# A change to a kernel

A Trainium2 kernel in Tile. Each change is traced through the code before it is run; then its result is given, and at the end why.

## The inputs

From the reference program:

~~~python
D_MODEL = 1024
BATCH = 1
SEQ = 512
DEPTH = 2
CHUNK = 64
MEM_LEN = 256
N_MIXERS = 2
N_A = (DEPTH + 1) // 2
N_B = DEPTH // 2
D_LRU = D_MODEL // 2
LRU_BLOCKS = 8
LRU_BLK = D_LRU // LRU_BLOCKS
CONV_WIDTH = 4
LRU_C = 8.0
FOX_HEADS = 8
FOX_HD = 64
FOX_WIDTH = FOX_HEADS * FOX_HD
Q_BLOCK = 128
XA_HEADS = 4
XA_HD = 128
XA_WIDTH = XA_HEADS * XA_HD
D_FF = 4 * D_MODEL
EPS = 1e-6
NEG_INF = -1e30
D_RWKV = D_MODEL // 2
HEAD_SIZE = 64
N_HEADS = D_RWKV // HEAD_SIZE
D_DECAY_LORA = max(32, int(round(1.8 * D_MODEL ** 0.5 / 32)) * 32)
D_AAA_LORA = max(32, int(round(1.8 * D_MODEL ** 0.5 / 32)) * 32)
D_MV_LORA = max(32, int(round(0.7 * D_MODEL ** 0.5 / 32)) * 32)
D_GATE_LORA = max(32, int(round(0.6 * D_MODEL ** 0.8 / 32)) * 32)
D_POOL = D_MODEL // 2
POOL_WINDOWS = (2, 4, 8, 16)
N_POOL_GROUPS = len(POOL_WINDOWS)
POOL_GROUP = D_POOL // N_POOL_GROUPS
D_FF_2 = ((8 * D_MODEL // 3 + 255) // 256) * 256
N_IN = N_SHIFT + D_POOL + 2 * D_MODEL
def setup_inputs(seed=0):
    out = dict(first_inputs(seed))
    for name, value in second_inputs(seed + 1).items():
        if name != "x":
            out[name + "_2"] = value
    return out
def setup_inputs(seed=0):
    import zlib
    import numpy as np
    out = dict(_drawn_inputs(seed))
    spreads = {}
    factors = {'norm_mem': 8.0,
     'xa_q_gain': 8.0,
     'xa_k_gain': 8.0,
     'b_rgate': 8.0,
     'b_igate': 8.0,
     'fox_q_gain': 8.0,
     'fox_k_gain': 8.0,
     'norm1_g_2': 3.423,
     'v_down_2': 5.148,
     'mu_v_2': 8.0,
     'w_up_2': 8.0,
     'a0_2': 8.0,
     'a_up_2': 3.713,
     'v0_2': 41.435,
     'v_up_2': 5.525,
     'k_k_2': 35.336,
     'k_a_2': 5.481,
     'r_k_2': 2.855,
     'lnx_g_2': 7.761,
     'lnx_b_2': 64.0,
     'pool_scale_2': 5.754,
     'norm2_g_2': 7.276}
    for name, (base, spread) in spreads.items():
        noise = np.random.default_rng([zlib.crc32(name.encode()), seed]).standard_normal(out[name].shape)
        drawn = base * np.exp(spread * noise) if base else spread * noise
        out[name] = __import__('jax').numpy.asarray(drawn.astype(out[name].dtype))
    for name, factor in factors.items():
        out[name] = (out[name] * factor).astype(out[name].dtype)
    return out
~~~

## The kernel

This version passes the check below. Parts that the changes do not touch are left out, as marked.

~~~python
import math
from contextlib import ExitStack, contextmanager
import concourse.bass as bass
import concourse.tile as tile
from concourse import mybir
from concourse._compat import with_exitstack
F32 = mybir.dt.float32
F32R = mybir.dt.float32r
BF16 = mybir.dt.bfloat16
I32 = mybir.dt.int32
I8 = mybir.dt.int8
AF = mybir.ActivationFunctionType
ALU = mybir.AluOpType
AX = mybir.AxisListType
PSUM = bass.MemoryType.PSUM
DRAM = bass.MemoryType.DRAM
P = 128
S = 512
D = 1024
KT = D // P
NTT = S // P
MEM = 256
FF = 4096
FF2 = 2816
EPS = 1e-6
EPS_GN = 64e-5
NEG = -1e30
# ... lines 28 to 43 left out
PARAMS, NPARAM = _param_layout()
CONSTS = dict(ident=(0, 128), tri=(128, 128), bones=(256, 128), rowm=(384, 2), invpos=(386, 16), m32=(402, 4))
CONSTS_B = dict(maskS=(0, 384), rst=(384, 512), identb=(896, 128), negb=(1024, 128))
class Net:
    def __init__(self, ctx, tc, aps):
# ... lines 49 to 51 left out
        self.const = ctx.enter_context(tc.tile_pool(name="const", bufs=1))
        self.keep = ctx.enter_context(tc.tile_pool(name="keep", bufs=1))
        self.kept = {"x": 8, "h": 16, "a": 16}
        self.kept.update(wst=3, w=4)
        self.pools, self.bufs = {}, {}
        self.params = self.const.tile([P, NPARAM], F32, tag="params", name="params")
        nc.sync.dma_start(out=self.params, in_=aps["params"])
        self.consts = self.const.tile([P, 406], F32, tag="consts", name="consts")
        for n, (o, w) in CONSTS.items():
            setattr(self, n, self.consts[:, o : o + w])
        self.smtag, self.ns = "sm", "ns"
        self.tail = self.mrs = None
        self.wpool = self.sqpool = False
        self.ones = self.const.tile([P, P], F32, tag="ones", name="ones")
        nc.vector.memset(self.ones, 1.0)
        self.ones_b = self.const.tile([P, 32], BF16, tag="ones_b", name="ones_b")
        nc.vector.memset(self.ones_b, 1.0)
    def nm(self, s):
        self.n += 1
        return f"{s}{self.n}"
    @contextmanager
    def stage(self, name, sbuf, psum):
        tc = self.tc
        with tc.tile_pool(name=name, bufs=1, reuse_waits="tile") as sp, \
             tc.tile_pool(name=name + "s", bufs=5, reuse_waits="tile") as self.sp, \
             tc.tile_pool(name=name + "p", bufs=1, space=PSUM, reuse_waits="tile") as pp:
            self.pools = {**{t: sp for t in sbuf}, **{t: pp for t in psum}}
            self.bufs = {**sbuf, **psum}
            self.wn = 0
            yield
    def t(self, tag, dt=F32, cols=512):
        while isinstance(self.bufs.get(tag), str):
            tag = self.bufs[tag]
        if tag in self.kept:
            return self.keep.tile([P, cols], dt, tag=tag, name=self.nm(tag), bufs=self.kept[tag])
        return self.pools[tag].tile([P, cols], dt, tag=tag, name=self.nm(tag), bufs=self.bufs[tag])
    def tr(self, tag):
        return self.t(tag, F32R)
    @contextmanager
    def smalls(self, tag):
        old, self.smtag = self.smtag, tag
        yield
        self.smtag = old
    def small(self, cols, name="sm", dt=F32, tag=None, bufs=None):
        tag = tag or self.smtag
        bufs = 4 if bufs is None and tag in ("hs", "ns") else bufs
        t = self.sp.tile([P, max(cols, 32)], dt, tag=tag, name=self.nm(name), bufs=bufs)
        return t[:, :cols]
    def par(self, name, k=None):
        o, w = PARAMS[name]
        if k is None:
            return self.params[:, o : o + w]
        return self.params[:, o + k : o + k + 1]
    def split_into(self, hi, lo, src, pool=False):
        self.nc.scalar.copy(hi, src)
        return (self.nc.gpsimd if pool else self.nc.vector).tensor_tensor(out=lo, in0=src, in1=hi.bitcast(F32), op=ALU.subtract)
    def split(self, src, tag):
        hi, lo = self.tr(tag), self.tr(tag)
        self.split_into(hi, lo, src)
        return hi, lo
    def gain_split(self, src, gain, hi, lo):
        nc = self.nc
        nc.scalar.activation(hi, src, AF.Copy, scale=gain)
        nc.vector.scalar_tensor_tensor(out=lo, in0=src, scalar=gain, in1=hi.bitcast(F32), op0=ALU.mult,
                                       op1=ALU.subtract)
    def wload(self, src, tag=None):
        n = src.shape[1]
        st = self.t("wst", F32, 1024)
        tags = ("w", "w", "wx", "wx") if "wx" in self.bufs else ("w",)
        if tag is None:
            tag = tags[self.wn % len(tags)]
            self.wn += 1
            hi, lo = self.t(tag, F32R, 1024), self.t(tag, F32R, 1024)
        else:
            hi, lo = self.tr(tag), self.tr(tag)
        self.nc.sync.dma_start(out=st[:, :n], in_=src)
        self.split_into(hi[:, :n], lo[:, :n], st[:, :n], self.wpool)
        return hi, lo
    def mm3(self, out, lhi, llo, rhi, rlo, start, stop):
        nc = self.nc
        nc.tensor.matmul(out, lhsT=lhi, rhs=rhi, start=start, stop=False)
        nc.tensor.matmul(out, lhsT=lhi, rhs=rlo, start=False, stop=False)
        self.last_mm = nc.tensor.matmul(out, lhsT=llo, rhs=rhi, start=False, stop=stop)
    def dense(self, blocks, rhs, evac):
        nk = len(rhs)
        for i, b in enumerate(blocks):
            whi, wlo = self.wload(b)
            ps = self.t("mm")
            for k in range(nk):
                c = slice(k * P, (k + 1) * P)
                self.mm3(ps, whi[:, c], wlo[:, c], rhs[k][0], rhs[k][1], k == 0, k == nk - 1)
            evac(i, ps)
    def dense_tok(self, blocks, lhs, ntt, evac):
        ws = [self.wload(b) for b in blocks]
        nk = 2 * len(blocks)
        for tt in range(ntt):
            t = slice(tt * P, (tt + 1) * P)
            ps = self.t("mm")
            for k in range(nk):
                whi, wlo = ws[k // 2]
                c = slice(k % 2 * 512, k % 2 * 512 + 512)
                self.mm3(ps, lhs[k][0][:, t], lhs[k][1][:, t], whi[:, c], wlo[:, c], k == 0, k == nk - 1)
            evac(tt, ps)
    def rsqrt(self, src, n, scale=1.0, eps=0.0, floor=None):
        nc = self.nc
        m = self.small(n, "rm")
        if floor is None:
# ... lines 159 to 170 left out
        return y
    def mean_sq(self, acc, n, np_):
        ss = np_[:, 0:n]
        for tt in range(n):
            self.nc.tensor.matmul(ss[:, tt : tt + 1], lhsT=acc[:, tt * P : (tt + 1) * P], rhs=self.ones[:, 0:1],
                                  start=True, stop=True)
        return self.rsqrt(ss, n, 1.0 / D, EPS)
    def bcast(self, rs, n, out):
        for tt in range(n):
            self.nc.tensor.matmul(out[:, tt * P : (tt + 1) * P], lhsT=rs[:, tt : tt + 1].to_broadcast([P, P]),
                                  rhs=self.ident, start=True, stop=True)
    def add_sq(self, acc, x, first):
        nc = self.nc
        sq = acc if first else self.t("sq")[:, : x.shape[1]]
        nc.scalar.activation(sq, x, AF.Square)
        if not first:
            (nc.gpsimd if self.sqpool else nc.vector).tensor_tensor(out=acc, in0=acc, in1=sq, op=ALU.add)
    def boundary(self, gain, shift=None, tag="h", out=None):
        nc = self.nc
        tail, self.tail = self.tail, None
        h = None if out else [(self.tr(tag), self.tr(tag)) for _ in range(KT)]
        held = {}
        for half in range(2):
            cols = slice(half * 256, half * 256 + 256)
            order = list(range(KT))
            nw = tail["spare"] if tail else 0
            if half and tail:
                nres = (4 if "wx" in self.bufs else 2) + nw
                order = order[KT - nres :] + order[: KT - nres]
            for n, j in enumerate(order):
                if tail:
                    if half and n < nres:
                        whi, wlo = held[j]
                    else:
                        whi, wlo = held[j] = self.wload(tail["blocks"][j], "a" if j < nw else None)
                    ps = self.t("mm")[:, :256]
                    nk = len(tail["rhs"])
                    for k, (rhi, rlo) in enumerate(tail["rhs"]):
                        c = slice(k * P, (k + 1) * P)
                        self.mm3(ps, whi[:, c], wlo[:, c], rhi[:, cols], rlo[:, cols], k == 0, k == nk - 1)
                    self.add_x(j, ps, tail["gain"], cols)
                if n == 0:
                    acc = self.t("acc")[:, :256]
                self.add_sq(acc, self.x[j][:, cols], n == 0)
            np_ = self.t("np")
            with self.smalls(self.ns):
                rs = self.mean_sq(acc, 2, np_)
            bc = np_[:, 256:]
            self.bcast(rs, 2, bc)
            for k, x in enumerate(self.x):
                t = self.t("hn")[:, :256]
                nc.vector.scalar_tensor_tensor(out=t, in0=x[:, cols], scalar=gain[:, k : k + 1], in1=bc, op0=ALU.mult,
                                               op1=ALU.mult)
                if out:
                    out(k, cols, t)
                    continue
                hi, lo = h[k][0][:, cols], h[k][1][:, cols]
                if shift is None:
                    self.last = self.split_into(hi, lo, t)
                else:
                    sh = shift[:, k : k + 1]
                    nc.scalar.activation(hi, t, AF.Identity, bias=sh)
                    self.last = nc.vector.scalar_tensor_tensor(out=lo, in0=t, scalar=sh, in1=hi.bitcast(F32), op0=ALU.add,
                                                   op1=ALU.subtract)
        return h
    def dense_first(self, blocks, rhs, evac, tags, ws=None):
        nk = len(rhs)
        ws = [self.wload(b) for b in blocks] if ws is None else ws
        pss = [self.t(tags[i]) for i in range(len(blocks))]
        for half in range(2):
            cols = slice(half * 256, half * 256 + 256)
            for w, ps in zip(ws, pss):
                for k in range(nk):
                    c = slice(k * P, (k + 1) * P)
                    whi, wlo = w
                    if isinstance(w, list):
                        (whi, wlo), c = w[k // 4], slice(k % 4 * P, k % 4 * P + P)
                    self.mm3(ps[:, cols], whi[:, c], wlo[:, c], rhs[k][0][:, cols], rhs[k][1][:, cols], k == 0,
                             k == nk - 1)
        for i, ps in enumerate(pss):
            evac(i, ps)
    def add_x(self, j, ps, gain=None, cols=slice(0, S)):
        nc = self.nc
        x = self.x[j][:, cols]
        if gain is None:
            nc.vector.tensor_tensor(out=x, in0=ps, in1=x, op=ALU.add)
        else:
            nc.vector.scalar_tensor_tensor(out=x, in0=ps, scalar=gain[:, j : j + 1], in1=x, op0=ALU.mult, op1=ALU.add)
    def mlp1(self, l):
        nc = self.nc
        self.sqpool = True
        with self.stage(f"m{l}", dict(WMLP, acc=2, sq=2, hn=3, t=2, ast=3, ada=2, adp=6), dict(np=1, mm=7)):
            h = self.boundary(self.par(f"norm_mlp{l}"))
            for g in range(4):
                act = []
                def evac(i, ps):
                    t = self.t("t")
                    nc.scalar.activation(t, ps, AF.Relu)
                    hi, lo = self.tr("a"), self.tr("a")
                    nc.scalar.activation(hi, t, AF.Square)
                    nc.vector.tensor_tensor(out=t, in0=t, in1=t, op=ALU.mult)
                    nc.vector.tensor_tensor(out=lo, in0=t, in1=hi.bitcast(F32), op=ALU.subtract)
                    act.append((hi, lo))
                w = self.a["w_mlp_in"][l, g * 8 : g * 8 + 8]
                if g == 0:
                    self.dense_first([w[i] for i in range(4)], h, evac, ["mm"] * 4)
                for i in range(4 if g == 0 else 0, 8):
                    self.dense([w[i]], h, evac)
                    if i in (2, 6) and g:
                        self.ada_piece(l, 3 * g + i // 4)
                    if i in (4, 6) and not g:
                        with self.tc.issue_after(self.last.ins):
                            self.ada_piece(l, i // 4 - 1 if i == 4 else 1)
                if g == 3:
                    self.ada_piece(l, 11)
                    self.tail = dict(blocks=[self.a["w_mlp_out"][l, g, j] for j in range(8)], rhs=act, gain=None, spare=0)
                    break
                for j in range(8):
                    self.dense([self.a["w_mlp_out"][l, g, j]], act, lambda _, ps: self.add_x(j, ps))
                    if j == 2:
                        self.ada_piece(l, 3 * g + 2)
    def head_norm(self, src, H, hd, tag, scale=None):
        nc = self.nc
        raw = self.t("raw")
        if scale is None:
            nc.scalar.copy(raw, src)
        else:
            nc.scalar.activation(raw, src, AF.Copy, scale=scale)
        sq = self.t("hsq")
        nc.scalar.activation(sq, raw, AF.Square)
        with self.smalls("hs"):
            ss = self.small(H, "hss")
            nc.vector.tensor_reduce(out=ss, in_=sq.rearrange("p (h d) -> p h d", h=H), axis=AX.X, op=ALU.add)
            rs = self.rsqrt(ss, H, 1.0 / hd, EPS)
        t = self.t(tag)
        nc.vector.tensor_tensor(out=t.rearrange("p (h d) -> p h d", h=H), in0=raw.rearrange("p (h d) -> p h d", h=H),
                                in1=rs.unsqueeze(2).to_broadcast([P, H, hd]), op=ALU.mult)
        return t
    def transpose_cols(self, toks, c, tag="tp"):
        ps = self.t(tag)
        for tt, t in enumerate(toks):
            self.nc.tensor.transpose(ps[:, tt * P : (tt + 1) * P], t[:, c * P : (c + 1) * P], self.ident)
        return ps
    def mem_load(self, l):
        nc = self.nc
        g = self.par(f"norm_mem{l}")
        h, acc = [], None
        for k in range(0, KT, 2):
            t = self.t("mem")
            nc.sync.dma_start(out=t.rearrange("p (a m) -> p a m", a=2),
                              in_=self.a["memT"][k * P : (k + 2) * P, :].rearrange("(a p) m -> p a m", p=P))
            hi, lo = self.tr("mh"), self.tr("mh")
            for j in range(2):
                c = slice(j * MEM, (j + 1) * MEM)
                self.gain_split(t[:, c], g[:, k + j : k + j + 1], hi[:, c], lo[:, c])
                h.append((hi[:, c], lo[:, c]))
            if self.mrs is None:
                acc = acc if k else self.t("macc")
                self.add_sq(acc, t, k == 0)
        if self.mrs is None:
            np_ = self.t("np")
            nc.vector.tensor_tensor(out=acc[:, :MEM], in0=acc[:, :MEM], in1=acc[:, MEM:], op=ALU.add)
            self.mrs = self.const.tile([P, 2], F32, tag="mrs", name="mrs")
            with self.smalls(self.ns):
                nc.vector.tensor_copy(self.mrs, self.mean_sq(acc, 2, np_))
        return h
    def mem_kv(self, l, h):
        nc = self.nc
        kn, vt = [], []
        for n in range(2):
            pss = [self.t("mm") for _ in range(2)]
            for kb in range(4):
                whi, wlo = self.wload(self.a["w_mem_kv"][l, n, kb])
                for j in range(2):
                    k, c = 2 * kb + j, slice(j * 512, j * 512 + 512)
                    for tt in range(2):
                        t = slice(tt * P, (tt + 1) * P)
                        self.mm3(pss[tt], h[k][0][:, t], h[k][1][:, t], whi[:, c], wlo[:, c], k == 0, k == KT - 1)
            for tt in range(2):
                rs = self.mrs[:, tt : tt + 1]
                if n == 0:
                    kn.append(self.head_norm(pss[tt], 4, P, "mtn", rs))
                else:
                    v = self.t("vm")
                    nc.scalar.activation(v, pss[tt], AF.Copy, scale=rs)
                    vt.append(v)
        khi, klo = [self.tr("kv") for _ in range(2)], [self.tr("kv") for _ in range(2)]
        for hd in range(4):
            ps = self.transpose_cols(kn, hd)
            c = slice((hd % 2) * MEM, (hd % 2 + 1) * MEM)
            self.gain_split(ps[:, :MEM], self.par(f"xa_k{l}"), khi[hd // 2][:, c], klo[hd // 2][:, c])
        return khi, klo, vt
    def cross(self, l, qn, kv):
        nc = self.nc
        khi, klo, vt = kv
        g = self.small(1, "xg")
        nc.vector.tensor_scalar(out=g, in0=self.par(f"xa_q{l}"), scalar1=1.0 / math.sqrt(P), scalar2=None, op0=ALU.mult)
        q = []
        for hd in range(4):
            ps = self.transpose_cols(qn, hd)
            hi, lo = self.tr("qk"), self.tr("qk")
            self.gain_split(ps, g, hi, lo)
            q.append((hi, lo))
        os = []
        for tt in range(NTT):
            t = slice(tt * P, (tt + 1) * P)
            sums = self.small(4, "sums")
            pts = []
            for hp in range(2):
                sc = self.t("sc")
                for j in range(2):
                    hd = 2 * hp + j
                    c = slice(j * MEM, (j + 1) * MEM)
                    self.mm3(sc[:, c], q[hd][0][:, t], q[hd][1][:, t], khi[hp][:, c], klo[hp][:, c], True, True)
                nm = self.small(2, "nm")
                nc.vector.tensor_reduce(out=nm, in_=sc.rearrange("p (h m) -> p h m", h=2), axis=AX.X, op=ALU.max,
                                        negate=True)
                pr = self.t("pr")
                for j in range(2):
                    c = slice(j * MEM, (j + 1) * MEM)
                    nc.scalar.activation(pr[:, c], sc[:, c], AF.Exp, bias=nm[:, j : j + 1],
                                         accum_out=sums[:, 2 * hp + j : 2 * hp + j + 1])
                pt = self.t("pt")
                for b in range(4):
                    c = slice(b * P, (b + 1) * P)
                    nc.tensor.transpose(pt[:, c], pr[:, c], self.ident)
                prt = self.t("prt")
                nc.vector.tensor_copy(prt, pt)
                pts.append(prt)
            po = self.t("po")
            for hd in range(4):
                c = slice(hd * P, (hd + 1) * P)
                for mt in range(2):
                    b = 2 * (hd % 2) + mt
                    nc.tensor.matmul(po[:, c], lhsT=pts[hd // 2][:, b * P : (b + 1) * P], rhs=vt[mt][:, c],
                                     start=mt == 0, stop=mt == 1)
            rinv = self.small(4, "rinv")
            nc.vector.reciprocal(rinv, sums)
            o = self.t("os")
            nc.vector.tensor_tensor(out=o.rearrange("p (h d) -> p h d", h=4), in0=po.rearrange("p (h d) -> p h d", h=4),
                                    in1=rinv.unsqueeze(2).to_broadcast([P, 4, P]), op=ALU.mult)
            os.append(o)
        return self.feat(os)
    def feat(self, os):
        o = [(self.tr("a"), self.tr("a")) for _ in range(4)]
        for half in range(2):
            cols = slice(half * 256, half * 256 + 256)
            for i in range(4):
                ps = self.t(("tp", "sc")[i % 2])[:, :256]
                for tt in range(2):
                    self.nc.tensor.transpose(ps[:, tt * P : (tt + 1) * P], os[2 * half + tt][:, i * P : (i + 1) * P],
                                             self.ident)
                self.split_into(o[i][0][:, cols], o[i][1][:, cols], ps)
        return o
    def w_out(self, l, ymix, ymem):
        w = self.a["w_out"]
        self.dense([w[l, j][:, :512] for j in range(8)], ymix, self.add_x)
        self.tail = dict(blocks=[w[l, j][:, 512:] for j in range(8)], rhs=ymem, gain=None, spare=4)
    def softplus_neg(self, src, n):
        nc = self.nc
# ... lines 431 to 449 left out
    def rglru(self, l):
        nc = self.nc
        with self.stage("rg", dict(WTOK, tmp=4, acc=1, macc="raw", sq="tmp", raw=2, hsq="raw", r="tmp", g="tmp", th="tmp",
                                   sb="tmp", tn=4, mem="tn", mtn="tn", mh="qk", qk=8, kv=4, vm="a", wr="a", us=4, z=4,
                                   os="z", sa=4, pr=2, prt=2, bc="acc"),
                        dict(mm=2, tp=2, np="tp", sc=2, pt=1, po=1)):
            self.rglru_body(l)
    def rglru_body(self, l):
# ... lines 458 to 507 left out
        for i in range(4):
# ... lines 509 to 519 left out
            zs.append(z)
        self.wpool = True
        kv = self.mem_kv(l, mh)
        qn = []
# ... lines 524 to 531 left out
        for i in range(4):
# ... lines 533 to 535 left out
            nc.vector.tensor_tensor_scan(out=us[i], data0=zs[i], data1=b, initial=0.0, op0=ALU.mult, op1=ALU.add)
        self.wpool = False
        ymix = []
        def evac_g(i, ps):
            g = self.t("g")
            nc.vector.tensor_tensor(out=g, in0=ps, in1=bc, op=ALU.mult)
            nc.scalar.activation(g, g, AF.Gelu_apprx_tanh)
            nc.vector.tensor_tensor(out=g, in0=g, in1=us[i], op=ALU.mult)
            ymix.append(self.split(g, "a"))
        ymem = self.cross(l, qn, kv)
        self.dense([self.a["w_in_a_g"][i] for i in range(4)], h, evac_g)
        self.w_out(l, ymix, ymem)
    def fox(self, l):
        self.sqpool = False
        with self.stage("fx", dict(WTOK, tmp=3, acc="tmp", sq="tmp", hn="tmp", raw="tmp", hsq="tmp", ct="tmp", tn=4,
                                   mem="tn", mtn="tn", mh="a", macc="tmp", qk=16, kv=4, vm="a", crow=1, clhs=2, pr=2, prt=2, os=4),
                        dict(np="tp", mm=2, tp=1, sc=3, pt=1, po=1)):
            self.fox_body(l)
    def fox_body(self, l):
        nc = self.nc
        h = self.boundary(self.par(f"norm_mix{l}"))
        cb = self.small(256, "cb", BF16, "cb", 1)
        st = self.t("clhs")
        nc.sync.dma_start(out=st[:, :256], in_=self.a["consts_b"][:, 896:1152])
        nc.gpsimd.tensor_copy(cb, st[:, :256])
        identb, negb = cb[:, :P], cb[:, P:]
        tokw = self.a["w_in_b_tok"]
        wf, wfs = self.t("clhs"), self.tr("clhs")
        wfh, wfl = wfs[:, 0:64], wfs[:, 64:128]
        nc.sync.dma_start(out=wf[:, :64], in_=self.a["w_f"])
        self.split_into(wfh, wfl, wf[:, :64])
        gq = self.small(1, "gq", tag="gq", bufs=1)
        nc.vector.tensor_scalar(out=gq, in0=self.par("fox_q"), scalar1=0.125, scalar2=None, op0=ALU.mult)
        qk = []
        def project(n, gain):
            tn = []
            self.dense_tok([tokw[n, kb] for kb in range(4)], h, NTT,
                           lambda tt, ps: tn.append(self.head_norm(ps, 8, 64, "tn")))
            lst = []
            for i in range(4):
                hi, lo = self.tr("qk"), self.tr("qk")
                self.gain_split(self.transpose_cols(tn, i), gain, hi, lo)
                lst.append((hi, lo))
            qk.append(lst)
# ... lines 580 to 602 left out
        clo = self.small(32, "clo")
        nc.vector.tensor_tensor(out=clo, in0=pc[:, :32], in1=chi.bitcast(F32), op=ALU.subtract)
        cvs = [c.rearrange("p (t h) -> p t h", h=8) for c in (chi.bitcast(F32), clo)]
        crow, clhs = None, []
# ... lines 607 to 628 left out
        def evac_v(tt, ps):
            v = self.t("a")
            nc.scalar.copy(v, ps)
            vt.append(v)
        self.dense_tok([tokw[2, kb] for kb in range(4)], h, NTT, evac_v)
        os = []
        for qb in range(NTT):
            t = slice(qb * P, (qb + 1) * P)
# ... lines 637 to 640 left out
            for hd in range(8):
                i, r = hd // 2, slice((hd % 2) * 64, (hd % 2) * 64 + 64)
                r32 = slice(hd % 4 * 32, hd % 4 * 32 + 32)
                sc = self.t("sc")
                self.mm3(sc[:, :nn], q[i][0][r, t], q[i][1][r, t], k[i][0][r, :nn], k[i][1][r, :nn], True, False)
                nc.tensor.matmul(sc[:, :nn], lhsT=clhs[hd // 4][r32, t], rhs=crow[r32, :nn], start=False, stop=False)
                nc.tensor.matmul(sc[:, t], lhsT=identb, rhs=negb, start=False, stop=True)
                nm = self.small(1, "fnm")
                nc.vector.tensor_reduce(out=nm, in_=sc[:, :nk], axis=AX.X, op=ALU.max, negate=True)
                pr = self.t("pr")
                nc.scalar.activation(pr[:, :nk], sc[:, :nk], AF.Exp, bias=nm, accum_out=sums[:, hd : hd + 1])
                pt = self.t("pt")
                for b in range(qb + 1):
                    c = slice(b * P, (b + 1) * P)
                    nc.tensor.transpose(pt[:, c], pr[:, c], self.ident)
                prt = self.t("prt")
                if hd % 2:
                    nc.scalar.copy(prt[:, :nk], pt[:, :nk])
                else:
                    nc.vector.tensor_copy(prt[:, :nk], pt[:, :nk])
                for b in range(qb + 1):
                    nc.tensor.matmul(po[:, hd * 64 : hd * 64 + 64], lhsT=prt[:, b * P : (b + 1) * P],
                                     rhs=vt[b][:, hd * 64 : hd * 64 + 64], start=b == 0, stop=b == qb)
            rinv = self.small(8, "frinv")
            nc.vector.reciprocal(rinv, sums)
            o = self.t("os")
            nc.vector.tensor_tensor(out=o.rearrange("p (h d) -> p h d", h=8),
                                    in0=po.rearrange("p (h d) -> p h d", h=8),
                                    in1=rinv.unsqueeze(2).to_broadcast([P, 8, 64]), op=ALU.mult)
            os.append(o)
        kv = self.mem_kv(l, self.mem_load(l))
        self.dense_tok([tokw[3, kb] for kb in range(4)], h, NTT,
                       lambda tt, ps: xqn.append(self.head_norm(ps, 4, P, "tn")))
        ymix = self.feat(os)
        ymem = self.cross(l, xqn, kv)
        self.w_out(l, ymix, ymem)
    def ada_setup(self):
        nc = self.nc
        self.cact = self.const.tile([P, 8], F32, tag="cact", name="cact")
        nc.scalar.activation(self.cact, self.par("c2"), AF.Silu)
        self.mod = [self.const.tile([P, 48], F32, tag=f"mod{l}", name=f"mod{l}") for l in range(2)]
    def ada_piece(self, l, q):
        nc = self.nc
        acc = self.t("ada")
        for kp in range(4):
            st = self.t("ast", F32, 1024)
            nc.sync.dma_start(out=st, in_=self.a["ada_w"][l, q, kp])
            for j in range(2):
                k = 2 * kp + j
                w = st[:, j * 512 : (j + 1) * 512]
                if k == 0:
                    nc.vector.tensor_scalar(out=acc, in0=w, scalar1=self.cact[:, 0:1], scalar2=None, op0=ALU.mult)
                else:
                    nc.vector.scalar_tensor_tensor(out=acc, in0=w, scalar=self.cact[:, k : k + 1], in1=acc,
                                                   op0=ALU.mult, op1=ALU.add)
        parts = [self.t("adp", BF16) for _ in range(3)]
        for n, p in enumerate(parts):
            nc.scalar.copy(p, acc)
            if n < 2:
                nc.vector.tensor_tensor(out=acc, in0=acc, in1=p, op=ALU.subtract)
        ps = self.t("np")
        for j in range(4):
            for n, p in enumerate(parts):
                nc.tensor.matmul(ps[:, j : j + 1], lhsT=p[:, j * P : (j + 1) * P], rhs=self.ones_b[:, 0:1],
                                 start=n == 0, stop=n == 2)
        c = slice(q * 4, q * 4 + 4)
        nc.vector.tensor_tensor(out=self.mod[l][:, c], in0=ps[:, :4], in1=self.par(f"ada_b{l}")[:, c], op=ALU.add)
    def mod_part(self, l, i):
        return self.mod[l][:, i * 8 : (i + 1) * 8]
    def mod_gain(self, l, i, g):
        t = self.small(8, "mg", tag="mg", bufs=2)
        self.nc.vector.scalar_tensor_tensor(out=t, in0=self.mod_part(l, i), scalar=1.0, in1=self.par(g), op0=ALU.add,
                                            op1=ALU.mult)
        return t
    def mlp2(self, l):
        nc = self.nc
        ht, at = ("a", "h") if l == 0 else ("h", "a")
        with self.stage(f"g{l}", dict(WMLP, acc=2, sq=2, hn=3, t=3), dict(np=1, mm=7)):
            h = self.boundary(self.mod_gain(l, 4, f"norm2_{l}"), self.mod_part(l, 3), ht)
            gt2 = self.mod_part(l, 5)
            gu = self.a["w_gu"]
            for g, (a, b) in enumerate(((0, 8), (8, 16), (16, 22))):
                act, box = [], []
                def evac(j, ps):
                    box.append(ps)
                    if len(box) == 2:
                        t = self.t("t")
                        nc.scalar.activation(t, box[0], AF.Silu)
                        nc.vector.tensor_tensor(out=t, in0=t, in1=box[1], op=ALU.mult)
                        act.append(self.split(t, at))
                        box.clear()
                if g == 0:
                    self.dense_first([gu[l, 0], gu[l, 22], gu[l, 1], gu[l, 23]], h, evac, ["mm"] * 4)
                for i in range(a if g else 2, b):
                    self.dense([gu[l, i], gu[l, 22 + i]], h, evac)
                wd = [self.a[f"w_down{g}"][l, j] for j in range(8)]
                if g == 2:
                    self.tail = dict(blocks=wd, rhs=act, gain=gt2, spare=0)
                else:
                    self.dense(wd, act, lambda j, ps: self.add_x(j, ps, gt2))
    def rwkv_consts(self):
        nc = self.nc
        self.maskS, self.rst = self.t("maskS", I8, 384), self.t("rst", BF16)
        for t, name in ((self.maskS, "maskS"), (self.rst, "rst")):
            o, n = CONSTS_B[name]
            st = self.t("E")
            nc.sync.dma_start(out=st[:, :n], in_=self.a["consts_b"][:, o : o + n])
            nc.gpsimd.tensor_copy(t, st[:, :n])
        self.xbuf = []
        for i in range(3):
            t = self.small(P, "xbuf", tag="xbuf", bufs=3)
            nc.gpsimd.memset(t, 0.0)
            self.xbuf.append(t)
        self.xn = 0
    def rwkv_scb(self):
        self.scbuf, self.d32 = [], []
        for n, tag, cols, lst in ((2, "d32", 256, self.d32), (2, "scb", 1536, self.scbuf)):
            for _ in range(n):
                t = self.t(tag, F32, cols)
                self.nc.gpsimd.memset(t, 0.0)
                lst.append(t.rearrange("p (c t) -> p c t", c=4))
    def shifted(self, ps, l, m, tag):
        nc = self.nc
        o = self.t(tag)
        nc.scalar.activation(o, ps, AF.Copy, scale=self.nmu[:, m : m + 1])
        nc.vector.scalar_tensor_tensor(out=o[:, 1:], in0=ps[:, : S - 1], scalar=self.par(f"mu{l}", m), in1=o[:, 1:],
                                       op0=ALU.mult, op1=ALU.add)
        return o
    def lora_decay(self, l, wa):
        nc = self.nc
        sub = lambda o, a, b: nc.vector.tensor_tensor(out=o, in0=a, in1=b.bitcast(F32), op=ALU.subtract)
        st = self.t("wst", F32, 1024)
        nc.sync.dma_start(out=st, in_=self.a["wa_up"][l])
        w, a, lo = [self.tr(self.at) for _ in range(3)]
        nc.scalar.copy(w, st[:, :512])
        nc.scalar.copy(a, st[:, 512:])
        h0, h1 = slice(0, 64), slice(64, 128)
        sub(lo[h0], st[h0, :512], w[h0])
        sub(lo[h1], st[h1, 512:], a[h1])
        xs = []
        for s, d in ((h0, h1), (h1, h0)):
# ... lines 782 to 784 left out
            xs.append(x)
        return dict(w=(w, lo, xs[0], h0), a=(a, lo, xs[1], h1))
    def lora_small(self, l, n, src):
        nc = self.nc
        st = self.t("wst", F32, 1024)[0:96, :512]
        nc.sync.dma_start(out=st, in_=self.a["gv_up1"][l, n])
        w, x = self.tr(self.at), self.tr(self.at)
        nc.scalar.copy(w[0:96, :], st)
        nc.vector.tensor_tensor(out=w[64:96, :], in0=st[64:96], in1=w[64:96, :].bitcast(F32), op=ALU.subtract)
        s = src[32 * n : 32 * n + 32, :]
        nc.scalar.copy(x[0:32, :], s)
        nc.scalar.copy(x[64:96, :], s)
        nc.vector.tensor_tensor(out=x[32:64, :], in0=s, in1=x[0:32, :].bitcast(F32), op=ALU.subtract)
        return w, x
    def mm_decay(self, out, op, fc):
        w, lo, x, r = op
        nc = self.nc
        nc.tensor.matmul(out, lhsT=w[:, fc], rhs=x, start=True, stop=False)
        nc.tensor.matmul(out, lhsT=lo[r, fc], rhs=x[r, :], start=False, stop=True)
    def wkv_prep(self, l, i, r, k, v, lora):
# ... lines 805 to 816 left out
        mid = c4(cum)[:, :, 63:64]
        tt(sx[:, :, 1:], c4(cum), mid.to_broadcast([P, 4, P]), ALU.subtract)
        nc.vector.tensor_scalar(out=sx[:, :, 0:1], in0=mid, scalar1=-1.0, scalar2=None, op0=ALU.mult)
        ex, ei = ext("ex"), sx
# ... lines 821 to 829 left out
        if l == 1:
# ... lines 831 to 835 left out
            nc.sync.dma_start(out=d, in_=self.vd[fc, :])
            tt(d, d, v, ALU.subtract)
            tt(d, d, sv, ALU.mult)
            tt(v, v, d, ALU.add)
# ... lines 840 to 843 left out
        sq = self.t("s0")
# ... lines 845 to 876 left out
        for src in (v, ka, be):
# ... lines 878 to 910 left out
    def wkv_prod(self, o):
# ... lines 912 to 914 left out
        for j in range(2):
            r0 = slice(j * 64, j * 64 + 64)
            for c in range(4):
# ... lines 918 to 922 left out
                self.last_cp = nc.vector.copy_predicated(self.scbuf[j][:, c, :], self.maskS, p[:, :384])
    def wkv_levels(self, o, last):
        nc = self.nc
        lq, ec = o["lq"], o["ec"]
# ... lines 927 to 970 left out
    def wkv_diag(self, low):
        nc = self.nc
        B, n = 32, 32
        lb = self.dram.tile([n * B * B], F32, tag="lb", name=self.nm("lb"), bufs=2)
# ... lines 975 to 983 left out
        eng = nc.gpsimd
# ... lines 985 to 990 left out
        xb = self.dram.tile([n * B * B], F32, tag="xb", name=self.nm("xb"), bufs=2)
# ... lines 992 to 1046 left out
    def wkv_out(self, l, i, o, lora):
# ... lines 1048 to 1054 left out
        nc.vector.tensor_scalar(out=sm, in0=sm, scalar1=1.0 / 64, scalar2=None, op0=ALU.mult)
        tt(g8(y), g8(y), sm.unsqueeze(2).to_broadcast([P, 8, 64]), ALU.subtract)
        sq = self.t("yt")
        nc.scalar.activation(sq, y, AF.Square)
        sv = self.small(8, "gv")
        nc.vector.tensor_reduce(out=sv, in_=g8(sq), axis=AX.X, op=ALU.add)
        rs = self.rsqrt(sv, 8, 1.0 / 64, EPS_GN)
        tt(g8(y), g8(y), rs.unsqueeze(2).to_broadcast([P, 8, 64]), ALU.mult)
# ... lines 1063 to 1072 left out
        return self.split(ya, self.at)
    def pool(self, g, ps):
        nc = self.nc
        z, src = self.t("s2"), None
        nc.scalar.copy(z, ps)
        src = z
# ... lines 1079 to 1086 left out
        nc.vector.scalar_tensor_tensor(out=o[:, w:], in0=src[:, w:], scalar=1.0 / w, in1=z[:, w:], op0=ALU.mult,
                                       op1=ALU.subtract)
        nc.vector.tensor_tensor(out=o[:, :w], in0=src[:, :w], in1=self.invpos[:, :w], op=ALU.mult)
        nc.vector.tensor_tensor(out=o[:, :w], in0=o[:, :w], in1=z[:, :w], op=ALU.subtract)
        return o
    def pool_mm(self, l, g, o, poolw):
        py = self.t("pp")
        self.nc.tensor.matmul(py, lhsT=poolw[:, g * P : (g + 1) * P], rhs=o, start=True, stop=True)
        hi, lo = (self.tr(t) for t in (("E", "E"), ("y", "gt"), (self.at,) * 2, (self.at,) * 2)[g])
        self.gain_split(py, self.par(f"pool_s{l}", g), hi, lo)
        return hi, lo
    def rwkv(self, l):
        nc = self.nc
        self.sqpool = False
        with self.stage(f"rw{l}", dict(WRW, acc="s1", sq="s0", hn="s2", maskS=1, rst=1, scb=2, dg=2, d32=2, lp=4, lq=4, ext=2, rkv=4,
                                       s0=2, s1=1, s2=2, s3=1, al=2, rho=2, be=1, ka=1, tok=6, E=2, D=2, z=2,
                                       y=1, yt="s2", gt=1),
                        dict(mm=2, np="pp", pp=2, inv=3, ch=1)):
            self.rwkv_body(l)
    def rwkv_body(self, l):
# ... lines 1107 to 1120 left out
        nc.sync.dma_start(out=poolw, in_=self.a["pool_w"][l])
        sh = []
        evac_s = lambda i, ps: sh.append(self.shifted(ps, l, 12 + i, at))
        blocks = [w[l, 12 + i] for i in range(3)]
        ws = [self.wload(blocks[0]), self.wload(blocks[1])]
        st = self.t("wst", F32, 1024)
        nc.sync.dma_start(out=st, in_=blocks[2])
        parts = [(self.tr("tok"), self.tr("tok")) for _ in range(2)]
        for i, (hi, lo) in enumerate(parts):
            self.split_into(hi, lo, st[:, i * 512 : i * 512 + 512])
        ws.append(parts)
        self.dense_first(blocks, h, evac_s, ["inv"] * 3, ws)
        self.rwkv_scb()
        wa, gl0, gl1 = sh
        nc.scalar.activation(wa[0:64, :], wa[0:64, :], AF.Tanh)
        nc.scalar.activation(gl0, gl0, AF.Sigmoid)
# ... lines 1137 to 1139 left out
        def pooled(g, ps):
            po.append(self.pool(g, ps))
            if g:
                yb.append(self.pool_mm(l, g - 1, po[g - 1], poolw))
        self.dense([w[l, 15 + g] for g in range(2)], h, pooled)
        lora = dict(self.lora_decay(l, wa), gl0=gl0, gup0=gup0, g=self.lora_small(l, 0, gl1))
        if l == 1:
            lora["v"] = self.lora_small(l, 1, gl1)
        self.dense([w[l, 15 + g] for g in range(2, 4)], h, lambda g, ps: pooled(2 + g, ps))
        def rkv_dense(i):
            o = []
            self.dense([w[l, 4 * j + i] for j in range(3)], h,
                       lambda j, ps: o.append(self.shifted(ps, l, 4 * j + i, "rkv")))
            return o
        def evac_b(j, ps):
            t = self.t("x")
            nc.scalar.copy(t, ps)
            mixed.append(t)
# ... lines 1158 to 1161 left out
        def evac_g1(j, ps):
            t = self.t("gt")
            nc.scalar.activation(t, ps, AF.Sigmoid)
            nc.vector.tensor_tensor(out=mixed[j], in0=mixed[j], in1=t, op=ALU.mult)
        gate, out = [], []
        def evac_g0(j, ps):
            t = self.t(("rkv", "rkv", "rkv", "rkv", "be", "ka", "s1", "s3")[j])
            nc.scalar.activation(t, ps, AF.Sigmoid)
            gate.append(t)
        def evac_a(j, ps):
            t = gate[j]
            nc.vector.tensor_tensor(out=t, in0=t, in1=ps, op=ALU.mult)
            nc.vector.tensor_tensor(out=t, in0=t, in1=mixed[j], op=ALU.add)
            out.append(self.split(t, ht))
# ... lines 1176 to 1179 left out
        self.wkv_prod(o)
        g1(0, 2)
        for i in range(4):
            if i < 3:
                nxt = self.wkv_prep(l, i + 1, *rkv, lora)
            with self.tc.issue_after(self.last_mm.ins):
                self.wkv_levels(o, i == 3)
            if i < 3:
                g1(2 * i + 2, 2 * i + 4)
            else:
                g0(4, 6)
            self.wkv_chain(o)
            if i < 3:
                self.wkv_prod(nxt)
            ya.append(self.wkv_out(l, i, o, lora))
            if i < 2:
                rkv = rkv_dense(i + 2)
            if i == 2:
                g0(0, 4)
            o = nxt
        g0(6, 8)
        self.dense([self.a["proj_a"][l, j] for j in range(8)], ya, evac_a)
        self.x = []
        for k in range(KT):
            t = self.t("x")
            nc.sync.dma_start(out=t, in_=self.xd[k * P : (k + 1) * P, :])
            self.x.append(t)
        self.tail = dict(blocks=[self.a["w_out2"][l, j] for j in range(8)], rhs=out, gain=gt1, spare=0)
    def final(self):
        nc = self.nc
        with self.stage("fin", dict(WMLP, acc=2, sq=2, hn=6), dict(np=1, mm=7)):
            self.boundary(self.par("final_g"), out=lambda k, cols, t: nc.sync.dma_start(
                out=self.a["out"][k * P : (k + 1) * P, cols], in_=t))
    def dump(self):
        nc = self.nc
        with self.stage("fin", dict(WMLP, acc=2, sq=2, hn=6), dict(np=1, mm=7)):
            self.boundary(self.par("final_g"), out=lambda k, cols, t: None)
            for k in range(KT):
                nc.sync.dma_start(out=self.a["out"][k * P : (k + 1) * P, :], in_=self.x[k])
    def load_x(self):
        self.nc.sync.dma_start(out=self.consts, in_=self.a["consts"])
        self.x = []
        for k in range(KT):
            t = self.t("x")
            self.nc.sync.dma_start(out=t, in_=self.a["xT"][k * P : (k + 1) * P, :])
            self.x.append(t)
WMLP = dict(wx=4)
WTOK = dict(wx=4)
WRW = dict()
ALL = ("rglru0", "mlp1_0", "fox1", "mlp1_1", "rwkv0", "mlp2_0", "rwkv1", "mlp2_1")
def program(ctx, tc, aps, stages=ALL):
    net = Net(ctx, tc, aps)
    dram = ctx.enter_context(tc.tile_pool(name="dram", bufs=1, space=DRAM))
    net.dram = dram
    net.xd = dram.tile([D, S], F32, tag="xd", name="xd")
    net.vd = dram.tile([512, S], F32, tag="vd", name="vd")
    if stages[0] != "rglru0":
        net.load_x()
    net.ada_setup()
    for l in range(2):
        if (f"rwkv{l}" in stages or f"mlp2_{l}" in stages) and f"mlp1_{l}" not in stages:
            with net.stage(f"ada{l}", dict(ast=4, ada=2, adp=6), dict(np=1)):
                for q in range(12):
                    net.ada_piece(l, q)
    if "rwkv1" in stages and "rwkv0" not in stages:
        net.nc.sync.dma_start(out=net.vd, in_=aps["vfirstT"])
# ... lines 1246 to 1251 left out
def _blocks(w, cols=P):
    import numpy as np
    k, n = w.shape
    return np.ascontiguousarray(
        w.reshape(k // P, P, n // cols, cols).transpose(2, 1, 0, 3).reshape(n // cols, P, (k // P) * cols))
def _tok_blocks(w):
    import numpy as np
    k, n = w.shape
    return np.ascontiguousarray(
        w.reshape(k // 256, 2, P, n // 512, 512).transpose(3, 0, 2, 1, 4).reshape(n // 512, k // 256, P, 1024))
def _blockdiag(w):
    import numpy as np
    o = np.zeros((P, 4, P), w.dtype)
    for b in range(8):
        r = slice((b % 2) * 64, (b % 2 + 1) * 64)
        o[r, b // 2, r] = w[b]
    return o.reshape(P, 512)
def _constants():
# ... lines 1270 to 1272 left out
    for g in range(2):
        for j in range(4):
            for b, v in ((0, 1), (8, 1), (16, -1), (24, -1)):
                rowm[32 * j + 4 * g + j + b, g] = v
    c = dict(ident=p == t, tri=t >= p, bones=p // 64 == t // 64, rowm=rowm,
             invpos=np.broadcast_to(1.0 / np.arange(1, 17), (P, 16)),
             m32=p // 32 == np.arange(4)[None])
    f32 = np.concatenate([c[k] for k in CONSTS], axis=1).astype(np.float32)
    mask = np.concatenate([t >= p, t > p, t >= p], axis=1)
    rst = np.broadcast_to(np.arange(S) % P != 0, (P, S))
    cb = dict(maskS=mask, rst=rst, identb=p == t, negb=np.where(t > p, NEG, 0.0))
    f32b = np.concatenate([cb[k] for k in CONSTS_B], axis=1).astype(np.float32)
    eye = np.repeat(np.eye(32, dtype=np.float32).reshape(8, 4, 32).transpose(1, 0, 2).reshape(4, 256), 32, axis=0)
    return f32, f32b, np.ascontiguousarray(eye)
def layout(inp):
# ... lines 1288 to 1291 left out
    def put(name, v):
        o, w = PARAMS[name]
        v = np.asarray(v).reshape(-1)
        n = -(-v.size // P)
        buf = np.zeros(n * P, v.dtype)
        buf[: v.size] = v
        par[:, o : o + n] = buf.reshape(n, P).T
# ... lines 1299 to 1310 left out
    put("fox_q", np.tile(f["fox_q_gain"][0], 2))
    put("fox_k", np.tile(f["fox_k_gain"][0], 2))
# ... lines 1313 to 1322 left out
    for l in range(2):
# ... lines 1324 to 1334 left out
        wa.append(np.concatenate([np.tile(g["w_up"][l], (2, 1)), np.tile(g["a_up"][l], (2, 1))], axis=1))
        vu = g["v_up"][0] if l else np.zeros((32, 512), w.dtype)
        gv1.append(np.stack([np.tile(v, (3, 1)) for v in (g["g_up"][l][128:], vu)]))
# ... lines 1338 to 1353 left out
    out["w_mlp_in"] = np.stack([_blocks(f["w_mlp_in"][l]) for l in range(2)])
    out["w_mlp_out"] = np.stack(
        [np.stack([_blocks(f["w_mlp_out"][l, g * 1024 : (g + 1) * 1024]) for g in range(4)]) for l in range(2)])
    out["w_in_a"] = _tok_blocks(f["w_in_a"][0][:, :512])
    out["w_in_a_g"] = _blocks(f["w_in_a"][0][:, 512:1024])
# ... lines 1359 to 1364 left out
def tile_net(ctx: ExitStack, tc: tile.TileContext, names, *args):
    program(ctx, tc, dict(zip(names, args)))
def kernel(**inputs):
    import concourse.bacc as _bacc
# ... lines 1369 to 1375 left out
    for name, a in lay.items():
        arrays[f"in_{name}_dram"] = a
        args.append(nc.dram_tensor(f"in_{name}_dram", a.shape, _mybir.dt.from_np(a.dtype), kind="ExternalInput").ap())
    args.append(nc.dram_tensor("out_0_dram", (D, S), F32, kind="ExternalOutput").ap())
    with _tile.TileContext(nc) as tc:
        tile_net(tc, list(lay) + ["out"], *args)
    r = _run(nc, [arrays], core_ids=[0])
    return _np.ascontiguousarray(r.results[0]["out_0_dram"].T)[None]
~~~

## The check

Each version is built for the chip and then run in the instruction-level simulator with its race detector on. The run must end, and the outputs must be finite and agree with the reference within bounds. A version can fail by a data race, a semaphore race, a deadlock, NaN or inf, wrong values, a read of memory that it has not written, or a refusal by the build. The simulator fills memory that was never written with NaN and refuses most reads of bytes that still belong to an earlier tile. Tile gives a tile its slot at its first write; tiles of one tag take their slots in the order in which the code first writes them, while other ready work may be reordered; a deadlock over slots is found when the kernel is built. The race detector takes semaphore waits and drains, with what follows from them, as order. Queue order serves between TensorE's matmuls and transposes, except in the row-tile case below; on another engine it does not order a compute instruction's write after an earlier compute instruction's read, whatever the distance. It also counts as data races, when nothing orders them, two engines on one PSUM bank and 32-partition quadrant, reads included; two matmuls from different row tiles of one tiling mode into one bank and quadrant; and two Pool instructions in which different Q7 cores both read or both write the same 16 partitions, the cores being counted from each operand's start partition. A wait on an engine's compute instruction covers its earlier compute instructions. Most reads of SBUF or PSUM bytes last written under another tensor's name are refused, padding included.

## Change 1, to the kernel above

~~~diff
--- before.py
+++ after.py
@@ -104,7 +104,8 @@
         return self.params[:, o + k : o + k + 1]
     def split_into(self, hi, lo, src, pool=False):
         self.nc.scalar.copy(hi, src)
-        return (self.nc.gpsimd if pool else self.nc.vector).tensor_tensor(out=lo, in0=src, in1=hi.bitcast(F32), op=ALU.subtract)
+        eng = self.nc.gpsimd if pool else self.nc.vector
+        return eng.tensor_tensor(out=lo, in0=src, in1=hi.bitcast(F32), op=ALU.subtract)
     def split(self, src, tag):
         hi, lo = self.tr(tag), self.tr(tag)
         self.split_into(hi, lo, src)
@@ -125,7 +126,10 @@
         else:
             hi, lo = self.tr(tag), self.tr(tag)
         self.nc.sync.dma_start(out=st[:, :n], in_=src)
-        self.split_into(hi[:, :n], lo[:, :n], st[:, :n], self.wpool)
+        step = n if "wx" in self.bufs else 512
+        for o in range(0, n, step):
+            c = slice(o, min(o + step, n))
+            self.split_into(hi[:, c], lo[:, c], st[:, c], self.wpool)
         return hi, lo
     def mm3(self, out, lhi, llo, rhi, rlo, start, stop):
         nc = self.nc
@@ -230,8 +234,8 @@
                 else:
                     sh = shift[:, k : k + 1]
                     nc.scalar.activation(hi, t, AF.Identity, bias=sh)
-                    self.last = nc.vector.scalar_tensor_tensor(out=lo, in0=t, scalar=sh, in1=hi.bitcast(F32), op0=ALU.add,
-                                                   op1=ALU.subtract)
+                    self.last = nc.vector.scalar_tensor_tensor(out=lo, in0=t, scalar=sh, in1=hi.bitcast(F32),
+                                                               op0=ALU.add, op1=ALU.subtract)
         return h
     def dense_first(self, blocks, rhs, evac, tags, ws=None):
         nk = len(rhs)
@@ -280,10 +284,11 @@
                         self.ada_piece(l, 3 * g + i // 4)
                     if i in (4, 6) and not g:
                         with self.tc.issue_after(self.last.ins):
-                            self.ada_piece(l, i // 4 - 1 if i == 4 else 1)
+                            self.ada_piece(l, i // 2 - 2)
                 if g == 3:
                     self.ada_piece(l, 11)
-                    self.tail = dict(blocks=[self.a["w_mlp_out"][l, g, j] for j in range(8)], rhs=act, gain=None, spare=0)
+                    wd = [self.a["w_mlp_out"][l, g, j] for j in range(8)]
+                    self.tail = dict(blocks=wd, rhs=act, gain=None, spare=0)
                     break
                 for j in range(8):
                     self.dense([self.a["w_mlp_out"][l, g, j]], act, lambda _, ps: self.add_x(j, ps))
@@ -668,10 +673,10 @@
                                     in0=po.rearrange("p (h d) -> p h d", h=8),
                                     in1=rinv.unsqueeze(2).to_broadcast([P, 8, 64]), op=ALU.mult)
             os.append(o)
+        ymix = self.feat(os)
         kv = self.mem_kv(l, self.mem_load(l))
         self.dense_tok([tokw[3, kb] for kb in range(4)], h, NTT,
                        lambda tt, ps: xqn.append(self.head_norm(ps, 4, P, "tn")))
-        ymix = self.feat(os)
         ymem = self.cross(l, xqn, kv)
         self.w_out(l, ymix, ymem)
     def ada_setup(self):
@@ -1207,12 +1212,12 @@
         self.tail = dict(blocks=[self.a["w_out2"][l, j] for j in range(8)], rhs=out, gain=gt1, spare=0)
     def final(self):
         nc = self.nc
-        with self.stage("fin", dict(WMLP, acc=2, sq=2, hn=6), dict(np=1, mm=7)):
+        with self.stage("fin", dict(WMLP, acc=2, sq=2, hn=8), dict(np=1, mm=7)):
             self.boundary(self.par("final_g"), out=lambda k, cols, t: nc.sync.dma_start(
                 out=self.a["out"][k * P : (k + 1) * P, cols], in_=t))
     def dump(self):
         nc = self.nc
-        with self.stage("fin", dict(WMLP, acc=2, sq=2, hn=6), dict(np=1, mm=7)):
+        with self.stage("fin", dict(WMLP, acc=2, sq=2, hn=8), dict(np=1, mm=7)):
             self.boundary(self.par("final_g"), out=lambda k, cols, t: None)
             for k in range(KT):
                 nc.sync.dma_start(out=self.a["out"][k * P : (k + 1) * P, :], in_=self.x[k])
~~~

### Trace

1. The hunks, in order.
- `split_into`: the engine choice moves into `eng`; same instructions.
- `wload`: where "wx" is not in `self.bufs`, the split runs in 512-column pieces; touches `wst`, `w` and a passed tag.
- `boundary`: a line is rewrapped.
- `mlp1`: the piece index becomes `i // 2 - 2`; the tail blocks get the name `wd`.
- `fox_body`: `ymix = self.feat(os)` moves ahead of `mem_load`, `mem_kv` and the fourth `dense_tok`; touches kept tag "a" (16 slots), PSUM "tp" and "sc", SBUF "os".
- `final` and `dump`: `hn` goes from 6 to 8.

2. `split_into`, `boundary`, `wd`. Operands, ops and return values read the same before and after, so `self.last` still names the same instruction.

3. Piece index. Old, i = 4: `4 // 4 - 1` = 0; i = 6: 1. New, i = 4: `4 // 2 - 2` = 0; i = 6: `6 // 2 - 2` = 1. Both pieces are written as before.

4. `wload` pieces. `WRW = dict()`, so the `rw` stages take step 512; the WMLP and WTOK stages keep step n, one trip over [0, n). For n = 1024: slices [0,512) and [512,1024). For n = 512: one slice. For n = 768: [0,512) and [512,768), capped by `min`. Every column of `hi` and `lo` below n is written, each from columns of `st` that the DMA wrote. `hi` is still first written before `lo`. The `wst` tile is released after its last reader, now the second subtract. Offsets are 2048 bytes, aligned for 4-byte elements. `self.wpool` is set only in `rglru_body` among the printed lines, and that stage has "wx". This hunk closes.

5. `hn=8`. Two more tiles of 512 × 4 B = 2 KiB, 4 KiB per partition. The "fin" stage holds wx 16, acc 4, sq 4, hn 16 = 40 KiB. The `mlp1` stage holds wx 16, acc 4, sq 4, hn 6, t 4, ast 12, ada 4, adp 6 = 56 KiB beside the same kept pool, so "fin" fits.

6. The moved `feat`: its data. It reads `os[0..3]`, all written in the `qb` loop above it, and `self.ident`. PSUM tiles "tp" (1 slot) and "sc" (3 slots) are each freed by their own `split_into`. No read moves ahead of its writer.

7. The moved `feat`: tag "a". `self.kept` gives "a" 16 slots. In the "fx" stage `mh="a"` and `vm="a"`, and `t()` follows these aliases to the kept pool. First writes of "a" in the new order:
- Tail of `mlp1`: `act`, 16 tiles, all read in `boundary` and then freed; `spare=0` adds none.
- `evac_v`: 4 tiles `vt`, last read in the `qb` loop, then freed.
- `feat(os)`: `o = [(self.tr("a"), self.tr("a")) for _ in range(4)]`, 8 tiles (ymix). Half 0 writes all eight. Their only reader is `self.dense([...], ymix, self.add_x)` in `w_out`.
- `mem_load`: k = 0, 2, 4, 6, each `hi, lo = self.tr("mh"), self.tr("mh")`, 8 tiles. Live total 8 + 8 = 16.
- `mem_kv`, n = 1: `v = self.t("vm")`, 2 tiles.
- `cross`: `feat`, 8 tiles (ymem).
Lines 580 to 602 and 607 to 628 of `fox_body` are left out; tiles there could only add to this count.

8. Does `vm` get a slot with 16 held? For n = 1 the loop over kb = 0..3 reads `h[0]` to `h[7]` into `pss[0]` and `pss[1]`. The `vm` writes read `pss[tt]` after k = 7, so every read of `mh` is either finished or independent of them: `pss[1]`'s last matmuls need only `mh`, weights and their own "mm" slot. The two "mm" slots for n = 1 are freed by `head_norm`, which uses "tmp" and "tn", not "a". `mem` tiles on "tn" are freed by `gain_split`, whose `mh` tiles take slots 9 to 16. So `mh` frees, `vm` takes 2: live total 8 + 2 = 10. This suspicion closes.

9. Does ymem fit? It needs 8 slots with ymix (8) and `vm` (2) live, which leaves 6. When is `vm` freed? Its readers are `rhs=vt[mt][:, c]` in the `po` matmuls of `cross`, tt = 0..3. `feat` half 0 reads `os[0]`, `os[1]` and writes the pairs i = 0, 1, 2 into six free slots. Pair i = 3 waits for `vm`, which waits for the `po` matmuls of tt = 3. Can those run while pair 3 waits? They need "sc", "pr", "pt", "prt", "po" and "os". The i = 3 PSUM tile is an "sc" tile, and in code order every `sc` tile of tt = 0..3 is first written before any `sc` tile of `feat`. So the scores of tt = 3 hold their slot first. `po` has 1 slot, freed by the multiply into `o`. "os" has 4 slots: the first four tiles are now freed early by the moved `feat`, so the four tiles of `cross` all fit. Program order also puts all `po` matmuls before `feat`. After tt = 3 both `vm` tiles free: 8 (ymix) + 8 (ymem) = 16, exactly the limit.

10. Comparison with the old order. There `mh` (8) and `vm` (2) came first, then ymix with `mh` freed, then ymem: the same 8 + 2 + 8 = 18 hand-over at the end, resolved by `vm` as in step 9. The new item is only the 16 of step 7. Is there a further live "a" tile at that point? `h` from `boundary` uses tag "h"; q and k use "qk"; `vt` of the forgetting attention is finished before `os[3]` exists. An unseen "a" tile would be read inside the `qb` loop or before it, unless it fed `cross` or `w_out`; the printed arguments of those are `xqn`, `kv`, `ymix`, `ymem`, and `xqn` is built on "tn". The count stays at 16.

11. Can the scheduler place an `mh` write early and block an engine? `mem_load` depends only on DMAs, but its "a" tiles are first written after ymix in code order. ymix needs `os[0]`, `os[1]` and slots: `vt` (4) + ymix (8) = 12, then `mh` takes 4 and waits for `vt`, whose readers in the `qb` loop precede it and need no "a" slot. A `mem` tile on "tn" may wait there, and nothing in the printed `qb` loop asks for "tn". No cycle forms.

12. The following stage. `w_out` leaves `rhs=ymem, spare=4`; `boundary` then loads 4 pairs on "a", 8 tiles, after ymix is freed by `dense`: 8 + 8 = 16, untouched by the diff.

13. Weighing. Four hunks emit the same or merely split instructions, and `hn=8` has room. The riskiest new access is the `mh` writes in `mem_load` while ymix holds 8 "a" slots: `self.kept = {"x": 8, "h": 16, "a": 16}` covers 8 + 8, and `vm` is written only from `pss` after k = 7, when `mh` can free. Values are computed from the same operands. The forecast is a pass, with a slot deadlock at build as the remaining risk, given that the count has no slack.

Verdict before the run: it passes the check (chance of passing: 85 in 100).

### Result

The version passed the check.

## Why change 1 passed

A near version read memory that it had not written, or went out of bounds:

~~~text
RuntimeError: Attempt to read data for sbuf tensor wst3497_17811 (id: 2757) accessed memory that's potentially conflicting with
  - wst3462_17674 (line 86, id: 2725)
~~~

From that version to this one:

~~~diff
--- before.py
+++ after.py
@@ -129,5 +129,5 @@
         step = n if "wx" in self.bufs else 512
         for o in range(0, n, step):
-            c = slice(o, o + step)
+            c = slice(o, min(o + step, n))
             self.split_into(hi[:, c], lo[:, c], st[:, c], self.wpool)
         return hi, lo
~~~

The place that could most easily break is the new piece loop in `wload`. The staging tile is always `self.t("wst", F32, 1024)`, but the DMA fills only `st[:, :n]`. In the `rw` stages `WRW = dict()` has no "wx", so `step` is 512, and any n that is not a multiple of 512 leaves a short last piece. `min(o + step, n)` ends that piece at n. The earlier kernel was protected by slicing `st[:, :n]` directly.

The near version used `slice(o, o + step)`. The likely caller is the tail of `mlp2(0)`: group `(16, 22)` gives 6 `act` pairs, so a `w_down2` block has 6 × 128 = 768 columns, and the next `boundary` likely runs in the `rw1` stage (that call and the layout are left out). The second piece then reads [512, 1024), of which columns 768 to 1023 were not written under this tile. The message fits: a read of `wst3497_17811` conflicts with `wst3462_17674`, an earlier tile of the same tag. It does not name the instruction or the columns.

The deciding rule, that most reads of bytes still belonging to an earlier tile are refused, is the check's and the message's, not a skill page's. The version was not run on a chip.

The trace in hindsight. Step 4 holds the line that the near run singles out: "[0,512) and [512,768), capped by `min`". It took n = 768 as an example without tracing it to `w_down2`, and step 13 ranked the "a" slots above it. Steps 7 to 12 recount correctly: ymix 8 + `mh` 8 = 16, 8 + 2 = 10, ymix 8 + ymem 8 = 16. Steps 10 and 11 rested partly on left-out lines of `fox_body` holding no further live "a" tile. The pass settles the doubt of step 13: the build found no slot deadlock, and the `hn=8` stage fits.

To carry over. When one operation over `[:, :n]` of a wider staging tile is cut into fixed-width pieces, list the n of every caller, tails handed to the next stage included, and check that the last piece ends at the column the DMA wrote.
